# A change to a kernel

A Trainium2 kernel in raw Bass. Each change is traced through the code before it is run; then its result is given, and at the end why.

## The inputs

From the reference program:

~~~python
D_MODEL = 2048
BATCH = 1
SEQ = 256
DEPTH = 1
N_META = 16
GRID_W = 64
ROW_WIN = 8
COL_WIN = 16
NA_HEAD_DIM = 64
NA_WIDTH = D_MODEL // 2
NA_HEADS = NA_WIDTH // NA_HEAD_DIM
SSM_WIDTH = D_MODEL // 2
SSM_GROUP = 16
SSM_GROUPS = SSM_WIDTH // SSM_GROUP
SSM_STATE = 64
DT_MIN = 1e-3
DT_MAX = 1e-1
D_FF = ((8 * D_MODEL // 3 + 255) // 256) * 256
CONV_W = 3
RMS_EPS = 1e-6
IN_SPLITS = [NA_WIDTH, 2 * NA_WIDTH, 3 * NA_WIDTH, 3 * NA_WIDTH + SSM_WIDTH,
             3 * NA_WIDTH + SSM_WIDTH + D_MODEL]
IN_COLS = 3 * NA_WIDTH + SSM_WIDTH + 2 * D_MODEL
kernel_name = "hybrid_natten_s5_convffn_encoder"
_drawn_inputs = setup_inputs
def setup_inputs(seed: int = 0) -> dict:
    key = jax.random.key(seed)
    ks = jax.random.split(key, 24)
    f32 = jnp.float32
    G, N, C = SSM_GROUPS, SSM_STATE, SSM_GROUP
    def nrm(k, shape, scale):
        return jax.random.normal(k, shape, f32) * scale
    n_idx = jnp.arange(N, dtype=f32)
    lam_re = -0.5 + 0.01 * jax.random.normal(ks[5], (DEPTH, 2, G, N), f32)
    lam_im = math.pi * n_idx + 0.01 * jax.random.normal(ks[6], (DEPTH, 2, G, N), f32)
    log_step = jax.random.uniform(ks[7], (DEPTH, 2, G), f32, math.log(DT_MIN), math.log(DT_MAX))
    b_scale = (2.0 * C) ** -0.5
    c_scale = (2.0 * N) ** -0.5
    return {
        "x": nrm(ks[0], (BATCH, SEQ, D_MODEL), 1.0),
        "meta_tokens": nrm(ks[1], (N_META, D_MODEL), 1.0),
        "norm1_g": 1.0 + nrm(ks[2], (DEPTH, D_MODEL), 0.02),
        "w_in": nrm(ks[3], (DEPTH, D_MODEL, IN_COLS), D_MODEL ** -0.5),
        "na_rpb": nrm(ks[4], (DEPTH, NA_HEADS, 2 * ROW_WIN - 1, 2 * COL_WIN - 1), 0.02),
        "ssm_lam_re": lam_re,
        "ssm_lam_im": lam_im,
        "ssm_log_step": log_step,
        "ssm_b_re": nrm(ks[8], (DEPTH, 2, G, N, C), b_scale),
        "ssm_b_im": nrm(ks[9], (DEPTH, 2, G, N, C), b_scale),
        "ssm_c_re": nrm(ks[10], (DEPTH, 2, G, C, N), c_scale),
        "ssm_c_im": nrm(ks[11], (DEPTH, 2, G, C, N), c_scale),
        "ssm_d": nrm(ks[12], (DEPTH, SSM_WIDTH), 1.0),
        "w_glu": nrm(ks[13], (DEPTH, SSM_WIDTH, SSM_WIDTH), SSM_WIDTH ** -0.5),
        "w_proj_na": nrm(ks[14], (DEPTH, NA_WIDTH, D_MODEL), NA_WIDTH ** -0.5),
        "w_proj_ssm": nrm(ks[15], (DEPTH, SSM_WIDTH, D_MODEL), SSM_WIDTH ** -0.5),
        "w_out": nrm(ks[16], (DEPTH, D_MODEL, D_MODEL), D_MODEL ** -0.5),
        "norm2_g": 1.0 + nrm(ks[17], (DEPTH, D_MODEL), 0.02),
        "w_up": nrm(ks[18], (DEPTH, D_MODEL, 2 * D_FF), D_MODEL ** -0.5),
        "conv_w": nrm(ks[19], (DEPTH, CONV_W, D_FF), CONV_W ** -0.5),
        "conv_b": nrm(ks[20], (DEPTH, D_FF), 0.01),
        "w_down": nrm(ks[21], (DEPTH, D_FF, D_MODEL), D_FF ** -0.5),
        "final_g": 1.0 + nrm(ks[22], (D_MODEL,), 0.02),
    }
def setup_inputs(seed=0):
    import zlib
    import numpy as np
    out = dict(_drawn_inputs(seed))
    spreads = {}
    factors = {'norm1_g': 8.0,
     'na_rpb': 23.808,
     'ssm_lam_re': 64.0,
     'ssm_lam_im': 27.286,
     'ssm_log_step': 25.911,
     'ssm_b_re': 39.76,
     'ssm_b_im': 39.432,
     'ssm_c_re': 39.392,
     'ssm_c_im': 39.568,
     'norm2_g': 3.647,
     'conv_b': 23.946,
     'final_g': 7.971}
    for name, (base, spread) in spreads.items():
        noise = np.random.default_rng([zlib.crc32(name.encode()), seed]).standard_normal(out[name].shape)
        drawn = base * np.exp(spread * noise) if base else spread * noise
        out[name] = __import__('jax').numpy.asarray(drawn.astype(out[name].dtype))
    for name, factor in factors.items():
        out[name] = (out[name] * factor).astype(out[name].dtype)
    return out
~~~

## The kernel

This version passes the check below. Parts that the changes do not touch are left out, as marked.

~~~python
import math
from contextlib import ExitStack
import numpy as np
import concourse.bass as bass
from concourse import mybir
D_MODEL = 2048
SEQ = 256
N_META = 16
GRID_W = 64
ROW_WIN = 8
COL_WIN = 16
DH = 64
HEADS = (D_MODEL // 2) // DH
HALF = D_MODEL // 2
GROUP = 16
GROUPS = HALF // GROUP
# ... lines 17 to 22 stand in the diff
LIVE = N_META - 2
NL = L - LIVE
KT = D_MODEL // P
KH = HALF // P
FT = D_FF // P
DEPTH = 4
UNIT = 1024
CB = 256
UKT = UNIT // CB
CHUNK = 4
NCH = L // CHUNK
PAIRS = GROUPS // 2
# ... lines 35 to 49 left out
def encoder_block(nc, x, meta, norm1_g, w_in, rpb, lam_re, lam_im, log_step, b_re, b_im, c_re, c_im,
                  ssm_d, w_glu, w_proj_na, w_proj_ssm, w_out, norm2_g, w_up, conv_w, conv_b, w_down,
                  final_g, out):
    F = mybir.dt.float32
    R = mybir.dt.float32r
# ... lines 55 to 57 left out
    ds = bass.ds
# ... lines 59 to 65 left out
    with ctx:
# ... lines 67 to 81 left out
        vm = nc.alloc_sbuf_tensor_at("v_meta", [N_META, KH, P], F, offset=o_tr)
# ... lines 83 to 95 left out
        X = at("scan_states", 0, [P, NCH + 1, 2 * DIRS, PAIRS])
# ... lines 97 to 103 left out
        stg = at("qkv_stage", o_u + 8704, [P, 2, 2, L])
        vst = at("v_stage", o_u + 8704 + 4352, [P, 3, CB])
# ... lines 106 to 109 left out
        CC = at("c_slots", o_p + 12288, [P, DIRS * PAIRS, 3, GROUP])
# ... lines 111 to 137 left out
        qm = at("q_meta", o_r + 21504, [P, KH, 2])
        km = at("k_meta", o_r + 21568, [P, KH, N_META])
# ... lines 140 to 144 left out
        S = at("scores", o_a + 13472, [P, 2, 2, L])
# ... lines 146 to 163 left out
        ps = ctx.enter_context(nc.psum_tensor("ps", [P, 8, 512], F))
# ... lines 165 to 169 left out
        s_used = sem("unit_consumed")
# ... lines 171 to 175 left out
        s_sq_used = sem("square_tile_summed")
# ... lines 177 to 180 left out
        s_nl = sem("norm_lo_made")
# ... lines 182 to 190 left out
        s_u = sem("u_chunks_ready")
        s_kev = sem("qkv_block_copied")
        s_kst = sem("qk_stored")
        s_vtd = sem("v_block_copied")
        s_vtp = sem("v_transposed")
        s_vcp = sem("v_copied")
        s_vst = sem("v_stored")
# ... lines 198 to 220 left out
        s_nm = sem("row_max_ready")
        s_e = sem("exp_made")
        s_p = sem("probs_ready")
        s_ptps = sem("probs_transposed")
        s_ptsb = sem("probs_copied")
        s_pv = sem("pv_summed")
        s_ah = sem("attn_hi_made")
        s_al = sem("attn_lo_made")
# ... lines 229 to 236 left out
        s_g = sem("gates_made")
# ... lines 238 to 241 left out
        s_mx = sem("mix_made")
        s_mh = sem("mix_hi_made")
        s_ml = sem("mix_lo_made")
        s_h1 = sem("h1_block_added")
        s_c = sem("conv_started")
        s_cd = sem("conv_made")
        s_ge = sem("hidden_gelu_made")
        s_fm = sem("hidden_made")
        s_fh = sem("hidden_hi_made")
        s_fl = sem("hidden_lo_made")
# ... lines 252 to 257 left out
        U_U, U_K, U_V, U_Q, U_G = 0, 16, 32, 48, 64
# ... lines 259 to 264 left out
        ITERS_IN = 2
# ... lines 266 to 270 left out
        def _(sp):
            sp.dma_start(xtok[0:N_META, 0, :], meta).then_inc(s_x, 16)
            sp.dma_start(xtok[N_META:P, 0, :], x[0, 0:P - N_META, :]).then_inc(s_x, 16)
            sp.dma_start(xtok[:, 1, :], x[0, P - N_META:2 * P - N_META, :]).then_inc(s_x, 16)
            sp.dma_start(xtok[0:N_META, 2, :], x[0, 2 * P - N_META:SEQ, :]).then_inc(s_x, 16)
            def load(base_u, k, src):
                if isinstance(base_u, int) and base_u + k < DEPTH:
                    pass
                else:
                    sp.wait_ge(s_lo, base_u + (k - DEPTH + 1))
                dst = slot(raw, k)
                if len(src.shape) == 3:
                    dst = dst.rearrange("p (t c) -> p t c", t=src.shape[1])
                sp.dma_start(dst, src).then_inc(s_raw[k % DEPTH], 16)
# ... lines 285 to 288 left out
            sp.wait_ge(s_xt, KT)
            sp.dma_start(xT_d, x0T[:, :, :].rearrange("p k t -> p (k t)")).then_inc(s_spill, 16)
            with sp.Fori(1, ITERS_IN) as i:
                load_in(U_U, 3 * HALF, i)
            sp.wait_ge(s_pad2, 16)
# ... lines 294 to 296 left out
            for first, col0 in ((U_K, HALF), (U_V, 2 * HALF), (U_Q, 0)):
                with sp.Fori(0, ITERS_IN) as i:
                    load_in(first, col0, i)
            load_in(U_G, 4 * HALF, 0, range(4))
            sp.wait_ge(s_pad3, 16 * GRID_W)
            sp.wait_ge(s_kst, 16 * 16)
            sp.wait_ge(s_vst, 16 * 8)
            sp.wait_ge(s_ysb, PAIRS)
# ... lines 305 to 314 stand in the diff
                                 v_d[0:2 * P, ds(b * P, P)].rearrange("(k p) c -> p k c", p=P)).then_inc(s_qkv[j], 16)
                    sp.dma_start(vs[0:N_META, j, 2, :], v_d[2 * P:L, ds(b * P, P)]).then_inc(s_qkv[j], 16)
                    for hh in range(2):
                        for r in range(QROWS):
                            row = b * (2 * DROWS) + (hh * DROWS + GRID_ROWS - 1 - QROWS - r)
                            sp.dma_start(bi[GRID_W * r:GRID_W * (r + 1), 2 * j + hh, :, :], skew_d[:, ds(row, EWIN), :])\
# ... lines 321 to 330 left out
            sp.wait_ge(s_used, U_PROJ)
            sp.wait_ge(s_spill, 16)
            sp.dma_start(xT[:, :, :].rearrange("p k t -> p (k t)"), xT_d).then_inc(s_xre, 16)
# ... lines 334 to 361 left out
        def norm_lo(pool, which, n):
            with pool.Fori(0, KT // DEPTH) as i:
                for k in range(DEPTH):
                    pool.wait_ge(s_nh, DEPTH * i + (KT * which + k + 1))
                    pool.tensor_tensor(hnl[:, ds(DEPTH * i + k, 1), 0:n].rearrange("p k n -> p (k n)"), tr[:, k, 0:n],
                                       hnh[:, ds(DEPTH * i + k, 1), 0:n].rearrange("p k n -> p (k n)").bitcast(F),
                                       ALU.subtract).then_inc(s_nl, 1)
# ... lines 369 to 383 left out
        def g_make(eng, pair, sl, d, t1, t2):
# ... lines 385 to 394 left out
            eng.tensor_tensor(b, pi.to_broadcast(full), c1.to_broadcast(full), ALU.mult)
            eng.drain()
# ... lines 397 to 402 stand in the diff
            pool.memset(padt[:, :], 0.0)
            pool.drain()
# ... lines 405 to 423 left out
            pool.wait_ge(s_pad1, 16)
            pool.dma_start(pad_d[:, GRID_W - COL_WIN:GRID_W - COL_WIN + RPB_COLS].rearrange("(h d) c -> h d c", h=HEADS),
# ... lines 426 to 432 stand in the diff
                                   stg[:, k, m, 0:n]).then_inc(s_kst, 16)
            def k_or_q(first, blocks_before, dst):
                with pool.Fori(0, ITERS_IN) as i:
# ... lines 436 to 449 stand in the diff
                    pool.dma_start(v_d[2 * P:L, ds(col, CB)], vst[0:N_META, 2, :]).then_inc(s_vst, 16)
            k_or_q(U_Q, 4, q_d)
            pool.wait_ge(s_pd, 1)
            pool.memset(Bm[:, :, :, :, :], 0.0)
            def w_bwd(p, k):
                pool.wait_ge(s_wtp, p + (k - 1)) if not (isinstance(p, int) and p + k < 2) else None
# ... lines 456 to 489 left out
            norm_lo(pool, 1, NL)
            split_loop(pool, lo_unit, U_UP, FT // 4, 16)
# ... lines 492 to 497 stand in the diff
            act.dma_start(drow[:, 0, :], ssm_d[0].rearrange("(q c) -> q c", q=PAIRS)).then_inc(s_par, 16)
            for n, g in enumerate((norm1_g[0], norm2_g[0], final_g)):
                act.dma_start(grow[n * KT:(n + 1) * KT, :], g.rearrange("(k p) -> k p", p=P)).then_inc(s_par, 16)
            for n in range(3):
                act.dma_start(crow[n % 2 * FT:(n % 2 + 1) * FT, n // 2, :],
                              conv_w[0, n].rearrange("(k p) -> k p", p=P)).then_inc(s_par, 16)
            act.dma_start(crow[FT:2 * FT, 1, :], conv_b[0].rearrange("(k p) -> k p", p=P)).then_inc(s_par, 16)
# ... lines 505 to 508 left out
            for r, c in enumerate((c_re, c_im)):
                for d in range(DIRS):
                    act.dma_start(cnat[:, d, :, r, :],
                                  c[0, d].rearrange("(k g) c n -> (g c) k n", k=KH)).then_inc(s_par, 16)
            for k in range(DEPTH):
                hi_unit(act, 0, k)
            def norm_squares(which, lo, n):
                src = xT if which else x0T
                with act.Fori(0, KT // 2) as i:
# ... lines 518 to 524 stand in the diff
                act.activation(rstd[:, 0:n], rstd[:, 0:n], ACT.Sqrt).then_inc(s_sd, 1)
            def norm_hi(which, n):
                with act.Fori(0, KT // DEPTH) as i:
                    for k in range(DEPTH):
                        act.wait_ge(s_nt, DEPTH * i + (KT * which + k + 1))
# ... lines 530 to 541 left out
            for d in range(DIRS):
                for q in range(2):
                    n = 2 * d + q
                    act.wait_ge(s_ctp, n + 1)
                    for h in range(2):
                        hs = slice(64 * h, 64 * h + 64)
                        for sl, part, sign in ((0, 0, 1.0), (1, 1, -1.0), (2, 0, -1.0)):
                            src = ps[64 * part:64 * part + 64, 4 + n % 2, :].rearrange("p (q g c) -> p q g c", g=2, c=GROUP)
                            last = act.activation(CC[hs, d * PAIRS + 16 * q:d * PAIRS + 16 * (q + 1), sl, :],
                                                  src[:, :, h, :], ACT.Copy, scale=sign)
                    last.then_inc(s_ccp, 1)
# ... lines 553 to 567 left out
            def tm_copy(p, k):
# ... lines 569 to 571 left out
                for j in range(CHUNK):
                    lo = (CHUNK - 1 - j) * 2 * GROUP
                    last = act.activation(Tm[32 * j:32 * j + 32, k % 2, :], ps[0:32, 4 + k % 2, lo:lo + P], ACT.Copy)
                last.then_inc(s_tm, 1)
# ... lines 576 to 580 left out
            act.wait_ge(s_ysb, PAIRS)
            act.activation(yT[:, :, LIVE:L], yT[:, :, LIVE:L], ACT.Gelu_apprx_tanh).then_inc(s_yg, 1)
# ... lines 583 to 604 stand in the diff
                att_exp(i, 0)
# ... lines 606 to 617 left out
            act.activation(ptm[:, :], ps[0:N_META, 2, 0:2 * HEADS], ACT.Copy).then_inc(s_m6, 1)
# ... lines 619 to 621 left out
            with act.Fori(0, 8) as i:
                for k in range(2):
                    for n in range(4):
                        hi_unit(act, (U_G + DEPTH) + 8 * i, 4 * k + n)
                    act.wait_ge(s_used, 8 * i + (U_G + 4 * (k + 1)))
                    for m in range(2):
                        last = act.activation(gates[:, ds(4 * i + (2 * k + m), 1), :].rearrange("p k n -> p (k n)"),
                                              ps[:, 2 * k + m, 0:NL], ACT.Sigmoid)
                    last.then_inc(s_g, 1)
            for q in range(2):
                for n in range(4):
                    hi_unit(act, U_GLU + DEPTH, 4 * q + n)
                act.wait_ge(s_used, U_GLU + 4 * (q + 1))
                if q:
                    act.wait_ge(s_z, 4)
                for m in range(4):
                    act.activation(gt[:, m, :], ps[:, 4 * q + m, 0:NL], ACT.Sigmoid).then_inc(s_sg, 1)
# ... lines 639 to 641 left out
            with act.Fori(0, 4) as i:
                for k in range(2):
# ... lines 644 to 654 stand in the diff
                for k in range(2):
                    for n in range(4):
# ... lines 657 to 663 stand in the diff
                                       scale=cvw[:, ds(f + FT, 1)], bias=cvw[:, ds(f + 3 * FT, 1)]).then_inc(s_c, 1)
# ... lines 665 to 676 stand in the diff
            act.wait_ge(s_h2, 1)
# ... lines 678 to 683 stand in the diff
            for j in range(1, CHUNK):
                last = dve.tensor_copy(drow[:, j, :], drow[:, 0, :])
            last.then_inc(s_rows, 1)
            for k in range(KT):
# ... lines 688 to 695 left out
            def norm(which, lo, n):
                dve.wait_ge(s_ss, which + 1)
                dve.tensor_scalar(rstd[:, 0:n], ps[:, 6, 0:n], 1.0 / D_MODEL, EPS, ALU.mult, ALU.add).then_inc(s_var, 1)
                dve.wait_ge(s_sd, which + 1)
                dve.reciprocal(rstd[:, 0:n], rstd[:, 0:n])
                dve.drain()
                src = xT if which else x0T
# ... lines 703 to 710 stand in the diff
                                op0=ALU.mult, op1=ALU.mult).then_inc(s_nt, 1)
# ... lines 712 to 804 left out
            dve.nop().then_inc(s_pd, 1)
            dve.wait_ge(s_spill, 16)
            with dve.Fori(0, ITERS_IN) as i:
                for k in range(2):
                    dve.wait_ge(s_used, 8 * i + (U_U + 4 * (k + 1)))
                    for m in range(2):
                        for b in range(PB):
                            for j in range(CHUNK):
                                src = ps[32 * b:32 * b + 32, 2 * k + m, 0:L].rearrange("p (c j) -> p j c", j=CHUNK)
                                pair = i * (4 * PB) + ((2 * k + m) * PB + b)
# ... lines 815 to 858 stand in the diff
                    dve.wait_ge(s_wtp, p + (k - 1))
                w_make(dve, p + k, k % 2, 0, t1v, t2v).then_inc(s_wd, 1)
                dve.drain()
            def s_copy(p, k):
                dve.wait_ge(s_sps, p + (k + 1))
                dst = X[:, 1:NCH + 1, :, ds(p + k, 1)].rearrange("p c r q -> p (r q) c")
                src = ps[:, 6 + k % 2, 0:4 * NCH].rearrange("p (r c) -> p r c", c=NCH)
                dve.tensor_copy(dst[:, 0:2, :], src[:, 0:2, :])
                dve.tensor_copy(dst[:, 2:4, :], src[:, 2:4, ::-1]).then_inc(s_ssb, 1)
# ... lines 868 to 891 left out
            dve.nop().then_inc(s_scan, 1)
# ... lines 893 to 897 left out
            def y_copy(p, i, k):
                dve.wait_ge(s_yps, p + (k + 1))
                b = k % PB
                for j in range(CHUNK):
                    js = slice(32 * j, 32 * j + 32)
                    dst = yT[32 * b:32 * b + 32, ds(i, 1), :].rearrange("p a (c j) -> p j (a c)", j=CHUNK)[:, j, :]
                    last = dve.scalar_tensor_tensor(
                        out=dst, in0=U[js, ds(p + k, 1), :].rearrange("p a c -> p (a c)"), scalar=drep[js, ds(p + k, 1)],
                        in1=ps[js, 6 + k % 2, 0:NCH], op0=ALU.mult, op1=ALU.add)
                last.then_inc(s_ysb, 1)
# ... lines 908 to 919 left out
            dve.tensor_tensor(ygl[:, :, :], yT[:, :, LIVE:L], ygh[:, :, :].bitcast(F), ALU.subtract).then_inc(s_ygl, 1)
            def att_scores(i, k):
# ... lines 922 to 930 stand in the diff
                    dve.scalar_tensor_tensor(
                        out=S[:, k % 2, t, N_META:L], in0=ps[:, bank + t, N_META:L], scalar=SCALE,
                        in1=bi[:, k, e0:e0 + GRID_ROWS, :].rearrange("p a b -> p (a b)"), op0=ALU.mult, op1=ALU.add)
                dve.tensor_scalar(S[:, k % 2, :, 0:N_META], ps[:, bank:bank + 2, 0:N_META], SCALE, None, ALU.mult)
# ... lines 935 to 937 left out
                dve.tensor_scalar(stat[:, k, 0, :], stat[:, k, 0, :], -1.0, None, ALU.mult).then_inc(s_nm, 1)
            def att_norm(i, k):
# ... lines 940 to 942 left out
                for t in range(2):
                    last = dve.tensor_scalar(S[:, k % 2, t, :], S[:, k % 2, t, :], stat[:, k, 1, t:t + 1], None, ALU.mult)
                last.then_inc(s_p, 1)
            def att_lo(i, j):
                dve.wait_ge(s_ah, 2 * i + (j + 1))
                dve.tensor_tensor(anl[:, ds(2 * i + j, 1), 2:NL].rearrange("p k n -> p (k n)"), ps[:, 6 + j, 0:SEQ],
                                  anh[:, ds(2 * i + j, 1), 2:NL].rearrange("p k n -> p (k n)").bitcast(F),
                                  ALU.subtract).then_inc(s_al, 1)
# ... lines 951 to 978 left out
            dve.tensor_tensor(anl[:, :, 0:2], ps[:, 3, 0:2 * KH].rearrange("p (b t) -> p b t", t=2),
                              anh[:, :, 0:2].bitcast(F), ALU.subtract).then_inc(s_al, 1)
            for n in range(KH):
# ... lines 982 to 984 left out
                dve.tensor_tensor(mt[:, n % 4, :], yT[:, n, LIVE:L], gt[:, n % 4, :], ALU.mult).then_inc(s_z, 1)
                if n % 4 == 3:
# ... lines 987 to 993 stand in the diff
                    dve.wait_ge(s_used, 8 * i + (U_PROJ + 4 * (k + 1)))
                    for m in range(2):
                        f = 4 * i + (2 * k + m)
                        dve.tensor_tensor(mt[:, 2 * k + m, :], ps[:, 4 * k + m, 0:NL],
                                          gates[:, ds(f, 1), :].rearrange("p k n -> p (k n)"), ALU.mult)
                        dve.tensor_tensor(gt[:, 2 * k + m, :], ps[:, 4 * k + 2 + m, 0:NL],
                                          gates[:, ds(f + KT, 1), :].rearrange("p k n -> p (k n)"), ALU.mult)
                    dve.drain()
                    for m in range(2):
                        dve.tensor_tensor(mt[:, 2 * k + m, :], mt[:, 2 * k + m, :], gt[:, 2 * k + m, :], ALU.add).then_inc(s_mx, 1)
# ... lines 1004 to 1010 left out
            with dve.Fori(0, 4) as i:
                for k in range(2):
                    dve.wait_ge(s_used, 8 * i + (U_OUT + 4 * (k + 1)))
                    for m in range(2):
                        h = xT[:, ds(4 * i + (2 * k + m), 1), LIVE:L].rearrange("p k n -> p (k n)")
                        last = dve.tensor_tensor(h, h, ps[:, 2 * k + m, 0:NL], ALU.add)
                    last.then_inc(s_h1, 1)
            norm(1, LIVE, NL)
            with dve.Fori(0, FT // 4) as i:
                for k in range(2):
                    for m in range(2):
# ... lines 1022 to 1024 left out
                        dve.scalar_tensor_tensor(out=c, in0=ps[:, 4 * k + m, 1:NL - 1], scalar=cvw[:, ds(f, 1)], in1=c,
                                                 op0=ALU.mult, op1=ALU.add)
                        dve.drain()
                        dve.scalar_tensor_tensor(out=cv[:, k, m, 0:SEQ - 1], in0=ps[:, 4 * k + m, 3:NL],
                                                 scalar=cvw[:, ds(f + 2 * FT, 1)], in1=cv[:, k, m, 0:SEQ - 1],
# ... lines 1030 to 1036 stand in the diff
                        f = 4 * i + (2 * k + m)
                        dve.wait_ge(s_fh, f + 1)
                        dve.tensor_tensor(al[:, ds(f, 1), :].rearrange("p k n -> p (k n)"), ge[:, k, m, :],
                                          ah[:, ds(f, 1), :].rearrange("p k n -> p (k n)").bitcast(F),
                                          ALU.subtract).then_inc(s_fl, 1)
            dve.wait_ge(s_used, U_END)
            for m in range(0, KT, 2):
                h = xT[:, m:m + 2, N_META:L]
                last = dve.tensor_tensor(h, h, ps[:, m // 2, :].rearrange("p (a b) -> p a b", a=2), ALU.add)
            last.then_inc(s_h2, 1)
            norm(2, N_META, SEQ)
            for k in range(KT):
# ... lines 1049 to 1053 left out
                if k % DEPTH == DEPTH - 1:
                    n = k // DEPTH
                    dve.wait_ge(s_ot, n + 1)
                    for t in range(2):
                        last = dve.tensor_copy(otok[:, t, 512 * n:512 * (n + 1)], ps[:, 2 * (n % 2) + t, :])
                    dve.drain()
# ... lines 1060 to 1065 stand in the diff
                for q in range(units):
                    k = k0 + q
                    pe.wait_ge(s_lo, base_u + (k + 1))
                    for m in range(2):
                        for t in range(UKT):
                            kt = q * UKT + t
                            cols = slice(t * CB + m * P, t * CB + (m + 1) * P)
# ... lines 1073 to 1076 left out
                    ins.then_inc(s_used, 1)
            pe.wait_ge(s_x, 64)
            pe.wait_ge(s_const, 2)
            for k in range(KT):
# ... lines 1081 to 1085 left out
                nc.tensor.transpose(ps[:, k % 4, 2 * P:L], xtok[0:N_META, 2, cs], ident[0:N_META, 0:N_META]).then_inc(s_xtp, 1)
# ... lines 1087 to 1095 left out
            def norm_sums(which, n):
                for k in range(KT):
# ... lines 1098 to 1104 stand in the diff
                d, q = n // 2, n % 2
                if n >= 2:
                    pe.wait_ge(s_ccp, n - 1)
                for b in range(4):
# ... lines 1109 to 1134 stand in the diff
                                                        stg[:, k, m, t * P:(t + 1) * P], ident[:, :])
                                ins = nc.tensor.transpose(ps[0:N_META, 5 + 2 * k, m * P:(m + 1) * P],
                                                          stg[:, k, m, 2 * P:L], ident[:, :])
                            ins.then_inc(s_vtp, 1)
# ... lines 1139 to 1205 left out
            def scores(i, k):
                j, hh = k // 2, k % 2
# ... lines 1208 to 1225 stand in the diff
                                            S[:, k % 2, t, c * P:(c + 1) * P], ident[:, :])
                    ins = nc.tensor.transpose(ps[0:N_META, 2 * (k % 2) + t, L:L + P], S[:, k % 2, t, 2 * P:L], ident[:, :])
# ... lines 1228 to 1236 stand in the diff
                mm(o, vs[:, j, 1, hs], PT[:, k % 2, SEQ:2 * SEQ], start=False, stop=False)
                mm(o, vs[0:N_META, j, 2, hs], PT2[:, k % 2, :], start=False, stop=True).then_inc(s_pv, 1)
            with pe.Fori(0, HEADS // 4) as i:
# ... lines 1240 to 1246 left out
                scores(i, 3)
                probs_t(i, 2)
# ... lines 1249 to 1255 stand in the diff
                ins = mm(ps[0:2, hh, b * N_META:(b + 1) * N_META], qm[hs, b, :], km[hs, b, :], start=True, stop=True)
            ins.then_inc(s_m1, 1)
            pe.wait_ge(s_m4, 1)
            for h in range(HEADS):
                b, hh = h // 2, h % 2
                ins = nc.tensor.transpose(ps[0:N_META, 2, 2 * h:2 * h + 2], sm[:, hh, b, :], ident[0:2, 0:2])
            ins.then_inc(s_m5, 1)
            pe.wait_ge(s_m6, 1)
            for h in range(HEADS):
                b, hh = h // 2, h % 2
# ... lines 1266 to 1296 stand in the diff
                pe.wait_ge(s_lo, base_u + (k + 1))
                xh = ah[:, kt, :] if isinstance(kt, int) else ah[:, ds(kt, 1), :].rearrange("p k n -> p (k n)")
                xl = al[:, kt, :] if isinstance(kt, int) else al[:, ds(kt, 1), :].rearrange("p k n -> p (k n)")
                for m in range(8):
                    g = 8 * (k % 2) + m
                    o = ps[:, g // 2, (g % 2) * SEQ:(g % 2 + 1) * SEQ]
                    cols = slice(m * P, (m + 1) * P)
                    mm(o, slot(whi, k)[:, cols], xh, start=first and g % 2 == 0, stop=False, skip_group_check=True)
# ... lines 1305 to 1311 stand in the diff
                for k in range(4):
                    down(U_DOWN + 4 * i, 2 * i + k // 2, k, False, False)
            for k in range(4):
                down(U_END - 4, FT - 2 + k // 2, k, False, k >= 2)
            norm_sums(2, SEQ)
            for n in range(KT // DEPTH):
                if n >= 2:
                    pe.wait_ge(s_oc, n - 1)
                for k in range(DEPTH):
                    pe.wait_ge(s_nt, 2 * KT + DEPTH * n + k + 1)
# ... lines 1322 to 1343 left out
~~~

## The check

Each version is built for the chip and then run in the instruction-level simulator with its race detector on. The run must end, and the outputs must be finite and agree with the reference within bounds. A version can fail by a data race, a semaphore race, a deadlock, NaN or inf, wrong values, a read of memory that it has not written, or a refusal by the build. The simulator fills memory that was never written with NaN and refuses most reads of bytes that still belong to an earlier tile. The race detector takes semaphore waits and drains, with what follows from them, as order. Queue order serves between TensorE's matmuls and transposes, except in the row-tile case below; on another engine it does not order a compute instruction's write after an earlier compute instruction's read, whatever the distance. It also counts as data races, when nothing orders them, two engines on one PSUM bank and 32-partition quadrant, reads included; two matmuls from different row tiles of one tiling mode into one bank and quadrant; and two Pool instructions in which different Q7 cores both read or both write the same 16 partitions, the cores being counted from each operand's start partition. A wait on an engine's compute instruction covers its earlier compute instructions. Most reads of SBUF or PSUM bytes last written under another tensor's name are refused, padding included.

## Change 1, to the kernel above

~~~diff
--- before.py
+++ after.py
@@ -17,6 +17,7 @@
 STATE = 64
 D_FF = ((8 * D_MODEL // 3 + 255) // 256) * 256
 EPS = 1e-6
+SEED = 3
 DIRS = 2
 P = 128
 L = N_META + SEQ
@@ -305,10 +306,7 @@
             with sp.Fori(0, KH // 2) as i:
                 for j in range(2):
                     b = 2 * i + j
-                    free = 4 * i + (2 * j - 2)
-                    if j == 1:
-                        sp.wait_ge(s_pv, 4 * i)
-                    sp.wait_ge(s_pv, 4 * i)
+                    sp.wait_ge(s_pv, 4 * i + (2 * j - 2 + SEED))
                     sp.dma_start(qs[:, j, :], q_d[ds(b, 1), :, :].rearrange("b p t -> p (b t)")).then_inc(s_qkv[j], 16)
                     sp.dma_start(ks[:, j, :], k_d[ds(b, 1), :, :].rearrange("b p t -> p (b t)")).then_inc(s_qkv[j], 16)
                     sp.dma_start(vs[:, j, 0:2, :],
@@ -397,6 +395,7 @@
             return eng.tensor_tensor(Gn[:, sl, d, :, :], t1[:, :, :], t2[:, :, :], ALU.add)
         @block.gpsimd
         def _(pool):
+            pool.sem_inc(s_nl, SEED)
             pool.memset(ones[:, :], 1.0).then_inc(s_const, 1)
             pool.memset(ident[:, :], 0.0)
             pool.memset(mask[:, :], 0.0)
@@ -426,7 +425,7 @@
                            rpb[0, :, ROW_WIN - GRID_ROWS:ROW_WIN - GRID_ROWS + DROWS, :]).then_inc(s_pad2, 16)
             norm_lo(pool, 0, L)
             split_loop(pool, lo_unit, U_U, ITERS_IN, 8)
-            def store_block(i, k, first, dst):
+            def store_block(i, k, dst):
                 for m in range(2):
                     n = dst.shape[2]
                     pool.dma_start(dst[ds(4 * i + (2 * k + m), 1), :, :].rearrange("b p t -> p (b t)"),
@@ -436,14 +435,14 @@
                     for k in range(2):
                         for n in range(4):
                             lo_unit(pool, (first + DEPTH) + 8 * i, 4 * k + n)
-                        pool.wait_ge(s_kev, 2 * i + (blocks_before + k + 1))
-                        store_block(i, k, first, dst)
+                        pool.wait_ge(s_kev, 2 * i + (blocks_before + k + 1) + SEED)
+                        store_block(i, k, dst)
             k_or_q(U_K, 0, k_d)
             with pool.Fori(0, ITERS_IN) as i:
                 for k in range(8):
                     lo_unit(pool, (U_V + DEPTH) + 8 * i, k)
                 for k in range(2):
-                    pool.wait_ge(s_vcp, 2 * i + (k + 1))
+                    pool.wait_ge(s_vcp, 2 * i + (k + 1) + SEED)
                     col = i * (2 * CB) + k * CB
                     pool.dma_start(v_d[0:2 * P, ds(col, CB)].rearrange("(k p) c -> p k c", p=P),
                                    vst[:, 0:2, :]).then_inc(s_vst, 16)
@@ -492,6 +491,8 @@
             split_loop(pool, lo_unit, U_DOWN, FT // 2 - 1, 4)
         @block.scalar
         def _(act):
+            for seeded in (s_ptsb, s_g, s_ge):
+                act.sem_inc(seeded, SEED)
             act.dma_start(rows[:, 0, :], lam_re[0].rearrange("d (q g) n -> (d q) (g n)", g=2)).then_inc(s_par, 16)
             act.dma_start(rows[:, 1, :], lam_im[0].rearrange("d (q g) n -> (d q) (g n)", g=2)).then_inc(s_par, 16)
             act.dma_start(lst[:, 0:2], log_step[0].rearrange("d (q g) -> (d q) g", g=2)).then_inc(s_par, 16)
@@ -518,7 +519,7 @@
                     for k in range(2):
                         if which == 0:
                             act.wait_ge(s_xt, 2 * i + (k + 1))
-                        act.wait_ge(s_sq_used, 2 * i + (KT * which + k)) if which else act.wait_ge(s_sq_used, 2 * i)
+                        act.wait_ge(s_sq_used, 2 * i + (KT * which + k - 1 + SEED))
                         act.activation(sq[:, k, 0:n], src[:, ds(2 * i + k, 1), lo:lo + n].rearrange("p k n -> p (k n)"),
                                        ACT.Square).then_inc(s_sq, 1)
                 act.wait_ge(s_var, which + 1)
@@ -583,22 +584,22 @@
             act.drain()
             act.activation(ygh[:, :, :], yT[:, :, LIVE:L], ACT.Copy).then_inc(s_ygh, 1)
             def att_exp(i, k):
-                act.wait_ge(s_nm, 4 * i + (k + 1))
+                act.wait_ge(s_nm, 4 * i + (k + 1) + SEED)
                 for t in range(2):
                     last = act.activation(S[:, k % 2, t, :], S[:, k % 2, t, :], ACT.Exp,
                                           bias=stat[:, k, 0, t:t + 1], accum_out=stat[:, k, 1, t:t + 1])
                 last.then_inc(s_e, 1)
             def att_pt(i, k):
-                act.wait_ge(s_ptps, 4 * i + (k + 1))
+                act.wait_ge(s_ptps, 4 * i + (k + 1) + SEED)
                 if k < 2:
-                    act.wait_ge(s_pv, 4 * i)
+                    act.wait_ge(s_pv, 4 * i + SEED)
                 else:
-                    act.wait_ge(s_pv, 4 * i + (k - 1))
+                    act.wait_ge(s_pv, 4 * i + (k - 1) + SEED)
                 act.activation(PT[:, k % 2, :], ps[:, 4 + k % 2, :], ACT.Copy)
                 two = ps[0:N_META, 2 * (k % 2):2 * (k % 2) + 2, L:L + P]
                 act.activation(PT2[:, k % 2, :].rearrange("p (t q) -> p t q", t=2), two, ACT.Copy).then_inc(s_ptsb, 1)
             def att_hi(i, j):
-                act.wait_ge(s_pv, 4 * i + 2 * (j + 1))
+                act.wait_ge(s_pv, 4 * i + 2 * (j + 1) + SEED)
                 act.activation(anh[:, ds(2 * i + j, 1), 2:NL].rearrange("p k n -> p (k n)"), ps[:, 6 + j, 0:SEQ],
                                ACT.Copy).then_inc(s_ah, 1)
             with act.Fori(0, HEADS // 4) as i:
@@ -644,11 +645,11 @@
                     for n in range(4):
                         hi_unit(act, (U_PROJ + DEPTH) + 8 * i, 4 * k + n)
                     for m in range(2):
-                        act.wait_ge(s_mx, 4 * i + (2 * k + m + 1))
+                        act.wait_ge(s_mx, 4 * i + (2 * k + m + 1) + SEED)
                         act.activation(hnh[:, ds(4 * i + (2 * k + m), 1), 0:NL].rearrange("p k n -> p (k n)"),
                                        mt[:, 2 * k + m, :], ACT.Copy).then_inc(s_mh, 1)
             split_loop(act, hi_unit, U_OUT, 4, 8)
-            act.wait_ge(s_h1, KT // 2)
+            act.wait_ge(s_h1, KT // 2 + SEED)
             norm_squares(1, LIVE, NL)
             norm_hi(1, NL)
             with act.Fori(0, FT // 4) as i:
@@ -657,7 +658,7 @@
                         hi_unit(act, (U_UP + DEPTH) + 16 * i, 8 * k + n)
                     act.wait_ge(s_used, 16 * i + (U_UP + 8 * k + 4))
                     if k == 0:
-                        act.wait_ge(s_ge, 4 * i)
+                        act.wait_ge(s_ge, 4 * i + SEED)
                     for m in range(2):
                         f = 4 * i + (2 * k + m)
                         act.activation(cv[:, k, m, :], ps[:, 4 * k + m, 2:NL], ACT.Identity,
@@ -665,12 +666,12 @@
                     for n in range(4, 8):
                         hi_unit(act, (U_UP + DEPTH) + 16 * i, 8 * k + n)
                     if k == 0:
-                        act.wait_ge(s_fl, 4 * i)
+                        act.wait_ge(s_fl, 4 * i + SEED)
                     for m in range(2):
                         act.wait_ge(s_cd, 4 * i + (2 * k + m + 1))
                         act.activation(ge[:, k, m, :], cv[:, k, m, :], ACT.Gelu_apprx_tanh).then_inc(s_ge, 1)
                     for m in range(2):
-                        act.wait_ge(s_fm, 4 * i + (2 * k + m + 1))
+                        act.wait_ge(s_fm, 4 * i + (2 * k + m + 1) + SEED)
                         act.activation(ah[:, ds(4 * i + (2 * k + m), 1), :].rearrange("p k n -> p (k n)"),
                                        ge[:, k, m, :], ACT.Copy).then_inc(s_fh, 1)
             split_loop(act, hi_unit, U_DOWN, FT // 2 - 1, 4)
@@ -678,6 +679,8 @@
             norm_squares(2, N_META, SEQ)
         @block.vector
         def _(dve):
+            for seeded in (s_nm, s_al, s_mx, s_h1, s_fm, s_fl, s_u, s_kev, s_vtd, s_vcp):
+                dve.sem_inc(seeded, SEED)
             dve.wait_ge(s_par, 16 * 19)
             dve.tensor_copy(rows[:, 2, :].rearrange("p (g n) -> p g n", g=2),
                             lst[:, 0:2].unsqueeze(2).to_broadcast([DIRS * PAIRS, 2, STATE]))
@@ -703,8 +706,7 @@
                 if which < 2:
                     with dve.Fori(0, KT // DEPTH) as i:
                         for k in range(DEPTH):
-                            if which or True:
-                                dve.wait_ge(s_nl, DEPTH * i + KT * which)
+                            dve.wait_ge(s_nl, DEPTH * i + (KT * which + SEED))
                             dve.scalar_tensor_tensor(
                                 out=tr[:, k, 0:n], in0=src[:, ds(DEPTH * i + k, 1), lo:lo + n].rearrange("p k n -> p (k n)"),
                                 scalar=gains[:, ds(DEPTH * i + (KT * which + k), 1)], in1=rstd[:, 0:n],
@@ -815,44 +817,41 @@
                                 last = dve.tensor_copy(U[32 * j:32 * j + 32, ds(pair, 1), :].rearrange("p a c -> p (a c)"),
                                                        src[:, j, :])
                     last.then_inc(s_u, 1)
-            def qkv(first, before, lo, n, stored, what):
-                with dve.Fori(0, ITERS_IN) as i:
+            def qkv_blocks(first, n, what, i, start):
+                for k in range(2):
+                    dve.wait_ge(s_used, 8 * i + (first + 4 * (k + 1)))
+                    if what == "v":
+                        dve.wait_ge(s_kst, 128)
+                        dve.wait_ge(s_vtp, 2 * i + SEED)
+                    elif what == "q":
+                        dve.wait_ge(s_vtp, 4 + SEED)
+                        dve.wait_ge(s_kst, 64 * i + 128)
+                    elif not start:
+                        dve.wait_ge(s_kst, 64 * i)
+                    for m in range(2):
+                        dve.tensor_copy(stg[:, k, m, 0:n], ps[:, 2 * k + m, 0:n])
+                        tile = ds(4 * i + (2 * k + m), 1)
+                        if what == "k":
+                            dve.tensor_copy(km[:, tile, :].rearrange("p a b -> p (a b)"), ps[:, 2 * k + m, 0:N_META])
+                        if what == "q":
+                            dve.tensor_copy(qm[:, tile, :].rearrange("p a b -> p (a b)"), ps[:, 2 * k + m, 0:2])
+                    dve.drain()
+                    dve.nop().then_inc(s_vtd if what == "v" else s_kev, 1)
+                if what == "v":
                     for k in range(2):
-                        dve.wait_ge(s_used, 8 * i + (first + 4 * (k + 1)))
-                        if what == "k":
-                            dve.wait_ge(s_kst, 64 * i)
-                        elif what == "v":
-                            dve.wait_ge(s_kst, 128)
-                            dve.wait_ge(s_vtp, 2 * i)
-                        else:
-                            dve.wait_ge(s_vtp, 4)
-                            dve.wait_ge(s_kst, 64 * i + 128)
-                        for m in range(2):
-                            last = dve.tensor_copy(stg[:, k, m, 0:n], ps[:, 2 * k + m, 0:n])
-                            if what == "k":
-                                dve.tensor_copy(km[:, ds(4 * i + (2 * k + m), 1), :].rearrange("p a b -> p (a b)"),
-                                                ps[:, 2 * k + m, 0:N_META])
-                            if what == "q":
-                                dve.tensor_copy(qm[:, ds(4 * i + (2 * k + m), 1), :].rearrange("p a b -> p (a b)"),
-                                                ps[:, 2 * k + m, 0:2])
+                        dve.wait_ge(s_vtp, 2 * i + (k + 1 + SEED))
+                        if k or not start:
+                            dve.wait_ge(s_vst, 64 * i + 32 * k)
+                        dve.tensor_copy(vst[:, 0:2, :], ps[:, 4 + 2 * k, :].rearrange("p (a b) -> p a b", a=2))
+                        dve.tensor_copy(vst[0:N_META, 2, :], ps[0:N_META, 5 + 2 * k, 0:CB])
+                        dve.tensor_copy(vm[:, ds(4 * i + 2 * k, 2), :].rearrange("p a b -> p (a b)"),
+                                        ps[0:N_META, 4 + 2 * k, 0:CB])
                         dve.drain()
-                        dve.nop().then_inc(s_kev if what != "v" else s_vtd, 1)
-                    if what == "v":
-                        for k in range(2):
-                            dve.wait_ge(s_vtp, 2 * i + (k + 1))
-                            if k:
-                                dve.wait_ge(s_vst, 64 * i + 32)
-                            else:
-                                dve.wait_ge(s_vst, 64 * i)
-                            dve.tensor_copy(vst[:, 0:2, :], ps[:, 4 + 2 * k, :].rearrange("p (a b) -> p a b", a=2))
-                            dve.tensor_copy(vst[0:N_META, 2, :], ps[0:N_META, 5 + 2 * k, 0:CB])
-                            dve.tensor_copy(vm[:, ds(4 * i + 2 * k, 2), :].rearrange("p a b -> p (a b)"),
-                                            ps[0:N_META, 4 + 2 * k, 0:CB])
-                            dve.drain()
-                            dve.nop().then_inc(s_vcp, 1)
-            qkv(U_K, 0, 0, L, None, "k")
-            qkv(U_V, 4, 0, L, None, "v")
-            qkv(U_Q, 8, LIVE, NL, None, "q")
+                        dve.nop().then_inc(s_vcp, 1)
+            for first, n, what in ((U_K, L, "k"), (U_V, L, "v"), (U_Q, NL, "q")):
+                qkv_blocks(first, n, what, 0, True)
+                with dve.Fori(1, ITERS_IN) as i:
+                    qkv_blocks(first, n, what, i, False)
             dve.memset(X[:, 0, :, :], 0.0)
             def w_fwd(p, k):
                 if not (isinstance(p, int) and p + k < 2):
@@ -922,9 +921,9 @@
                 dve.wait_ge(s_qk, 4 * i + (k + 1))
                 dve.wait_ge(s_bm, 4 * i + (k + 1))
                 if k < 2:
-                    dve.wait_ge(s_ptps, 4 * i)
+                    dve.wait_ge(s_ptps, 4 * i + SEED)
                 else:
-                    dve.wait_ge(s_ptps, 4 * i + (k - 1))
+                    dve.wait_ge(s_ptps, 4 * i + (k - 1) + SEED)
                 bank = 2 * (k % 2)
                 for t in range(2):
                     e0 = QROWS * (1 - t)
@@ -987,7 +986,7 @@
                     for m in range(n - 3, n + 1):
                         dve.wait_ge(s_zh, m + 1)
                         dve.tensor_tensor(zl[:, m, :], mt[:, m % 4, :], zh[:, m, :].bitcast(F), ALU.subtract).then_inc(s_zl, 1)
-            dve.wait_ge(s_g, 16)
+            dve.wait_ge(s_g, 16 + SEED)
             dve.wait_ge(s_zl, KH)
             with dve.Fori(0, 4) as i:
                 for k in range(2):
@@ -1030,7 +1029,7 @@
                                                  op0=ALU.mult, op1=ALU.add).then_inc(s_cd, 1)
                     dve.wait_ge(s_used, 16 * i + (U_UP + 8 * (k + 1)))
                     for m in range(2):
-                        dve.wait_ge(s_ge, 4 * i + (2 * k + m + 1))
+                        dve.wait_ge(s_ge, 4 * i + (2 * k + m + 1) + SEED)
                         dve.tensor_tensor(ge[:, k, m, :], ge[:, k, m, :], ps[:, 4 * k + 2 + m, 0:SEQ], ALU.mult)\
                            .then_inc(s_fm, 1)
                     for m in range(2):
@@ -1060,6 +1059,8 @@
                     dve.nop().then_inc(s_oc, 1)
         @block.tensor
         def _(pe):
+            for seeded in (s_pv, s_sq_used, s_vtp, s_ptps):
+                pe.sem_inc(seeded, SEED)
             mm = nc.tensor.matmul
             def product(base_u, k0, units, xh, xl, lo, n, banks, kt0=0, last_unit=True):
                 kts = units * UKT
@@ -1098,7 +1099,7 @@
                     pe.wait_ge(s_sq, KT * which + k + 1)
                     ins = mm(ps[:, 6, 0:n], ones[:, :], sq[:, k % 2, 0:n], start=k == 0, stop=k == KT - 1)
                     ins.then_inc(s_sq_used, 1)
-                pe.wait_ge(s_sq_used, KT * (which + 1))
+                pe.wait_ge(s_sq_used, KT * (which + 1) + SEED)
                 pe.nop().then_inc(s_ss, 1)
             norm_sums(0, L)
             for n in range(4):
@@ -1109,26 +1110,26 @@
                     ins = nc.tensor.transpose(ps[:, 4 + n % 2, b * P:(b + 1) * P],
                                               cnat[:, d, 4 * q + b, :, :].rearrange("p r n -> p (r n)"), ident[:, :])
                 ins.then_inc(s_ctp, 1)
-            pe.wait_ge(s_nl, KT)
+            pe.wait_ge(s_nl, KT + SEED)
             for first, lo, n, name in ((U_U, 0, L, "u"), (U_K, 0, L, "k"), (U_V, 0, L, "v"), (U_Q, LIVE, NL, "q")):
                 with pe.Fori(0, ITERS_IN) as i:
                     for k in range(2):
                         if name == "u":
-                            pe.wait_ge(s_u, 2 * i)
+                            pe.wait_ge(s_u, 2 * i + SEED)
                         elif name == "k":
-                            pe.wait_ge(s_u, 4)
-                            pe.wait_ge(s_kev, 2 * i)
+                            pe.wait_ge(s_u, 4 + SEED)
+                            pe.wait_ge(s_kev, 2 * i + SEED)
                         elif name == "v":
-                            pe.wait_ge(s_kev, 4)
-                            pe.wait_ge(s_vtd, 2 * i)
+                            pe.wait_ge(s_kev, 4 + SEED)
+                            pe.wait_ge(s_vtd, 2 * i + SEED)
                         else:
-                            pe.wait_ge(s_vtd, 4)
-                            pe.wait_ge(s_kev, 2 * i + 4)
+                            pe.wait_ge(s_vtd, 4 + SEED)
+                            pe.wait_ge(s_kev, 2 * i + 4 + SEED)
                         product(first + 8 * i, 4 * k, 4, hnh, hnl, lo, n, (2 * k, 2 * k + 1))
                     if name == "v":
                         for k in range(2):
-                            pe.wait_ge(s_vtd, 2 * i + (k + 1))
-                            pe.wait_ge(s_vcp, 2 * i)
+                            pe.wait_ge(s_vtd, 2 * i + (k + 1) + SEED)
+                            pe.wait_ge(s_vcp, 2 * i + SEED)
                             for m in range(2):
                                 for t in range(2):
                                     nc.tensor.transpose(ps[:, 4 + 2 * k, t * CB + m * P:t * CB + (m + 1) * P],
@@ -1208,18 +1209,18 @@
                 if hh == 0:
                     pe.wait_ge(s_qkv[j], 64 * i + 64)
                 if k < 2:
-                    pe.wait_ge(s_nm, 4 * i)
-                    pe.wait_ge(s_ptsb, 4 * i)
+                    pe.wait_ge(s_nm, 4 * i + SEED)
+                    pe.wait_ge(s_ptsb, 4 * i + SEED)
                 else:
-                    pe.wait_ge(s_nm, 4 * i + (k - 1))
-                    pe.wait_ge(s_ptsb, 4 * i + (k - 1))
+                    pe.wait_ge(s_nm, 4 * i + (k - 1) + SEED)
+                    pe.wait_ge(s_ptsb, 4 * i + (k - 1) + SEED)
                 hs = slice(DH * hh, DH * (hh + 1))
                 for t in range(2):
                     ins = mm(ps[:, 2 * hh + t, 0:L], qs[hs, j, 2 + t * P:2 + (t + 1) * P], ks[hs, j, :], start=True, stop=True)
                 ins.then_inc(s_qk, 1)
             def probs_t(i, k):
                 pe.wait_ge(s_p, 4 * i + (k + 1))
-                pe.wait_ge(s_ptsb, 4 * i + (k - 1)) if k >= 2 else pe.wait_ge(s_ptsb, 4 * i)
+                pe.wait_ge(s_ptsb, 4 * i + (k - 1) + SEED) if k >= 2 else pe.wait_ge(s_ptsb, 4 * i + SEED)
                 for t in range(2):
                     for c in range(2):
                         nc.tensor.transpose(ps[:, 4 + k % 2, c * SEQ + t * P:c * SEQ + (t + 1) * P],
@@ -1228,9 +1229,9 @@
                 ins.then_inc(s_ptps, 1)
             def values(i, k):
                 j, hh = k // 2, k % 2
-                pe.wait_ge(s_ptsb, 4 * i + (k + 1))
+                pe.wait_ge(s_ptsb, 4 * i + (k + 1) + SEED)
                 if hh == 0:
-                    pe.wait_ge(s_al, 2 * i)
+                    pe.wait_ge(s_al, 2 * i + SEED)
                 hs = slice(DH * hh, DH * (hh + 1))
                 o = ps[hs, 6 + j, 0:SEQ]
                 mm(o, vs[:, j, 0, hs], PT[:, k % 2, 0:SEQ], start=True, stop=False)
@@ -1249,7 +1250,7 @@
                 values(i, 2)
                 probs_t(i, 3)
                 values(i, 3)
-            pe.wait_ge(s_ptsb, HEADS)
+            pe.wait_ge(s_ptsb, HEADS + SEED)
             for h in range(HEADS):
                 b, hh = h // 2, h % 2
                 hs = slice(DH * hh, DH * (hh + 1))
@@ -1266,31 +1267,31 @@
                 hs = slice(DH * hh, DH * (hh + 1))
                 ins = mm(ps[hs, 3, 2 * b:2 * b + 2], vm[:, b, hs], ptm[:, 2 * h:2 * h + 2], start=True, stop=True)
             ins.then_inc(s_m7, 1)
-            pe.wait_ge(s_al, KH + 1)
+            pe.wait_ge(s_al, KH + 1 + SEED)
             with pe.Fori(0, 8) as i:
                 for k in range(2):
-                    pe.wait_ge(s_g, 2 * i)
+                    pe.wait_ge(s_g, 2 * i + SEED)
                     product(U_G + 8 * i, 4 * k, 4, hnh, hnl, LIVE, NL, (2 * k, 2 * k + 1))
-            pe.wait_ge(s_g, 16)
+            pe.wait_ge(s_g, 16 + SEED)
             pe.wait_ge(s_ygl, 1)
             for k in range(4):
                 product(U_GLU, 2 * k, 2, ygh, ygl, 0, NL, (2 * k, 2 * k + 1))
             pe.wait_ge(s_zl, KH)
             with pe.Fori(0, 4) as i:
                 for k in range(2):
-                    pe.wait_ge(s_mx, 4 * i)
+                    pe.wait_ge(s_mx, 4 * i + SEED)
                     product(U_PROJ + 8 * i, 4 * k, 2, anh, anl, 0, NL, (4 * k, 4 * k + 1))
                     product(U_PROJ + 8 * i, 4 * k + 2, 2, zh, zl, 0, NL, (4 * k + 2, 4 * k + 3))
             pe.wait_ge(s_ml, KT)
             with pe.Fori(0, 4) as i:
                 for k in range(2):
-                    pe.wait_ge(s_h1, 2 * i)
+                    pe.wait_ge(s_h1, 2 * i + SEED)
                     product(U_OUT + 8 * i, 4 * k, 4, hnh, hnl, 0, NL, (2 * k, 2 * k + 1))
             norm_sums(1, NL)
-            pe.wait_ge(s_nl, 2 * KT)
+            pe.wait_ge(s_nl, 2 * KT + SEED)
             with pe.Fori(0, FT // 4) as i:
                 for k in range(2):
-                    pe.wait_ge(s_fm, 4 * i)
+                    pe.wait_ge(s_fm, 4 * i + SEED)
                     product(U_UP + 16 * i, 8 * k, 4, hnh, hnl, 0, NL, (4 * k, 4 * k + 1))
                     product(U_UP + 16 * i, 8 * k + 4, 4, hnh, hnl, 2, SEQ, (4 * k + 2, 4 * k + 3))
             def down(base_u, kt, k, first, final):
@@ -1305,7 +1306,7 @@
                     mm(o, slot(whi, k)[:, cols], xl, start=False, stop=False, skip_group_check=True)
                     ins = mm(o, slot(wlo, k)[:, cols], xh, start=False, stop=final, skip_group_check=True)
                 ins.then_inc(s_used, 1)
-            pe.wait_ge(s_fl, FT)
+            pe.wait_ge(s_fl, FT + SEED)
             for k in range(4):
                 down(U_DOWN, k // 2, k, k < 2, False)
             with pe.Fori(1, FT // 2 - 1) as i:
~~~

### Trace

**Step 1. Hunks in order.**
- `SEED = 3`: a Python constant.
- SP attention loads: two waits on `s_pv` per `j` become one at `4 * i + (2 * j - 2 + SEED)`. It guards `qs`, `ks`, `vs` and `bi`.
- Pool: seeds `s_nl`; `store_block` loses an unused argument; the `s_kev` and `s_vcp` waits shift by 3.
- Act: seeds `s_ptsb`, `s_g`, `s_ge`; the square wait gets a new formula on `s_sq_used`, guarding `sq`; waits on `s_nm`, `s_ptps`, `s_pv`, `s_mx`, `s_h1`, `s_ge`, `s_fl`, `s_fm` shift.
- DVE: seeds ten semaphores; the `s_nl` wait shifts; `qkv` is split into a peeled trip 0 and `Fori(1, ITERS_IN)`, touching `stg`, `km`, `qm`, `vst`, `vm` and PSUM banks 0 to 7; the `s_ptps`, `s_g`, `s_ge` waits shift.
- PE: seeds `s_pv`, `s_sq_used`, `s_vtp`, `s_ptps`; its waits on seeded names shift.

**Step 2. Does each seed come from the engine that later increments the name?**
- PE: `s_pv` on the last `mm` of `values`; `s_sq_used` in `norm_sums`; `s_vtp` on transposes; `s_ptps` in `probs_t`.
- Act: `s_ptsb` in `att_pt`; `s_g` on the sigmoid; `s_ge` on the gelu.
- Pool: `s_nl` in `norm_lo`.
- DVE: `s_nm`, `s_al`, `s_mx`, `s_h1`, `s_fm`, `s_fl`, `s_u` on vector instructions; `s_kev`, `s_vtd`, `s_vcp` on nops after a drain.

All eighteen agree. Each seed is the first thing its engine issues, with no wait before it, so it precedes every later increment of that name and no cycle can hold it back. No seeded name counts DMA completions; `s_kst`, `s_vst` and `s_qkv` stay unseeded, so the multiple-of-16 counting that the Trainium skill's DMA page describes is untouched.

**Step 3. Is a wait on a seeded name left without the shift?** An unshifted one would pass three increments early.
- `s_nl`: DVE `KT * which + SEED`, PE `KT + SEED` and `2 * KT + SEED`.
- `s_sq_used`: Act, and PE `KT * (which + 1) + SEED`.
- `s_u`: PE `2 * i + SEED`, `4 + SEED`. `s_kev`: Pool, and three in PE. `s_vtd`: four in PE. `s_vtp`: three in DVE. `s_vcp`: Pool and PE.
- `s_nm`: Act, and two in `scores`. `s_ptsb`: `scores`, `probs_t`, `values`, `HEADS + SEED`. `s_ptps`: Act, and two in DVE. `s_pv`: SP, `att_pt`, `att_hi`. `s_al`: `2 * i + SEED`, `KH + 1 + SEED`.
- `s_g`: two in PE, one in DVE. `s_mx`: Act and PE. `s_h1`: Act and PE. `s_ge`: Act and DVE. `s_fm`: Act and PE. `s_fl`: Act and PE.

The reverse error, a shift on an unseeded name, could hang. `s_qk`, `s_bm`, `s_e`, `s_p`, `s_ah`, `s_fh`, `s_cd`, `s_zl`, `s_kst` and `s_vst` carry no shift in any printed line. Both directions hold for what is printed; waits inside omitted lines cannot be checked.

**Step 4. SP attention loads: can slot 0 be overwritten too soon?** The new wait is `sp.wait_ge(s_pv, 4 * i + (2 * j - 2 + SEED))`.
- i=0: j=0 waits for 1, j=1 for 3. The seed alone meets both.
- i=1: j=0 waits for 5, two increments past the seed, which are heads 0 and 1 of trip 0. j=1 waits for 7, all four heads.
- i=3: 13 and 15, meaning 10 and 12 heads done.

The old wait was on all four heads for either `j`, so j=0 now loads while heads 2 and 3 are running. `scores` and `values` use `j = k // 2`, so heads 2 and 3 touch `qs[:, 1]`, `ks[:, 1]` and `vs[:, 1]` only. For heads 0 and 1, `values(i, 1)` ends in `.then_inc(s_pv, 1)`, and the check lets that wait cover PE's earlier score reads.

**Step 5. Who else uses the reloaded `bi` slots?** j=0 writes `bi[..., 0 and 1]`; DVE reads `bi[:, k, ...]` in `att_scores`. That read precedes `s_nm`, then the exp and `s_e`, `att_norm` and `s_p`, `probs_t` and `s_ptps`, `att_pt` and `s_ptsb`, then `values` and `s_pv`. Each link is a printed wait, apart from `att_norm`'s own waits at lines 940 to 942. The score reads and `s_nm` are on one engine, in order, so the wait covers them. `att_scores` itself waits `s_bm` at `4 * i + (k + 1)`, so whatever produces `s_bm` for heads 0 and 1 has finished.

Could a later load fill an earlier count? `s_qkv[j]` receives 64 per trip. PE's wait for `64 * i + 64` is passed before `values(i, 2 * j)`, hence before the next DMA into that `j`. No two trips share an open count. The semaphore of the `bi` DMAs is in lines left out.

**Step 6. The square wait.** With t = 2i + k, the count past the seed is `KT * which + t - 1`. `sq[:, k]` was last read by the matmul of tile t-2, whose increment makes the count t-1.
- which=0, t=0: threshold 2, met by the seed. t=1: 3. t=2: 4, so tile 0 has been consumed. t=15: 17, so 14 tiles, index 13.
- which=1, t=0: 18, so 15 increments, ending with tile 14, the last reader of `sq[0]`. t=1: 19, all 16.

The old wait was tighter by one in most trips, but PE waits `s_sq` at `KT * which + k + 1` before reading, and the buffers alternate. The relaxation leaves no open write.

**Step 7. The peeled QKV loop.** `ITERS_IN` is 2.
- "k", i=0: no `s_kst` wait; the old one was for 0. i=1: `s_kst` at 64, all four i=0 stores.
- "v", i=0: 128, and `s_vtp` at 3, the seed. i=1: `s_vtp` at 5, both transposes of trip 0, before `stg` is rewritten.
- "q": `s_vtp` at 7, all four; `s_kst` at 128, then 192.
- `vst`: i=0, k=0 has no wait; then 32, 64 and 96, matching two 16-count DMAs per block. Only one block's stores are in flight at a time.

PE's counterparts: the v transposes wait `s_vtd` at 4, 5 then 6, 7 and `s_vcp` at 3 then 5. DVE's copies wait `s_vtp` at 4, 5 then 6, 7. No cycle closes. In the k, v and q trips banks 0 to 3 are rewritten only after `s_u`, `s_kev` or `s_vtd` of the preceding trip, so PE and DVE stay apart there.

Do slices survive a Python integer? `ds(4 * i + (2 * k + m), 1)` becomes `ds(0, 1)` and so on, and `vm` gets widths of two tiles. Order (k, v, q), extents (`L`, `L`, `NL`) and the copied columns are unchanged.

**Step 8. End counts.** `s_h1`: 2 × 4 = 8 = `KT // 2`, plus 3. `s_g`: 16 plus 3. `s_al`: 8 plus the meta increment, so 9 + 3 = `KH + 1 + SEED`. `s_fl`: `FT` plus 3. `s_ptsb`: 16 plus 3. All are reachable.

**Step 9. Weighing.** No printed line gives a race, a hang or changed arithmetic. The riskiest new access is the early reload of slot 0 by SP, closed by `sp.wait_ge(s_pv, 4 * i + (2 * j - 2 + SEED))` with `j = k // 2`. What remains is an unshifted wait, or a `bi` semaphore, inside omitted lines. The forecast is a pass.

Verdict before the run: it passes the check (chance of passing: 88 in 100).

### Result

The version passed the check.

## Why change 1 passed

A near version failed with a data race:

~~~text
RaceCondition: Single-core race (core 0)
WRITE(qkv_stage_71) without proper synchronization with prior op READ(qkv_stage_71) that updates qk_stored to 16, but this WRITE only waited on qk_stored >= 0. The prior op is SDMA packets on SWDGE queue 0 (qPoolDynamic) engines 0,1,2,3,4,5,6,7,8,9,10,11,12,13,14,15 (#2 on engine 0).
[cut]
~~~

From that version to this one:

~~~diff
--- before.py
+++ after.py
@@ -818,5 +818,5 @@
                                                        src[:, j, :])
                     last.then_inc(s_u, 1)
-            def qkv_blocks(first, n, what, i):
+            def qkv_blocks(first, n, what, i, start):
                 for k in range(2):
                     dve.wait_ge(s_used, 8 * i + (first + 4 * (k + 1)))
@@ -827,5 +827,5 @@
                         dve.wait_ge(s_vtp, 4 + SEED)
                         dve.wait_ge(s_kst, 64 * i + 128)
-                    elif not isinstance(i, int):
+                    elif not start:
                         dve.wait_ge(s_kst, 64 * i)
                     for m in range(2):
@@ -841,5 +841,5 @@
                     for k in range(2):
                         dve.wait_ge(s_vtp, 2 * i + (k + 1 + SEED))
-                        if k or not isinstance(i, int):
+                        if k or not start:
                             dve.wait_ge(s_vst, 64 * i + 32 * k)
                         dve.tensor_copy(vst[:, 0:2, :], ps[:, 4 + 2 * k, :].rearrange("p (a b) -> p a b", a=2))
@@ -850,7 +850,7 @@
                         dve.nop().then_inc(s_vcp, 1)
             for first, n, what in ((U_K, L, "k"), (U_V, L, "v"), (U_Q, NL, "q")):
-                qkv_blocks(first, n, what, 0)
+                qkv_blocks(first, n, what, 0, True)
                 with dve.Fori(1, ITERS_IN) as i:
-                    qkv_blocks(first, n, what, i)
+                    qkv_blocks(first, n, what, i, False)
             dve.memset(X[:, 0, :, :], 0.0)
             def w_fwd(p, k):
~~~

The place that could most easily have broken is the second trip of the "k" projection, where DVE rewrites `stg` while Pool's stores of the first trip may still be reading it. `elif not start:` followed by `dve.wait_ge(s_kst, 64 * i)` protects it. The call `qkv_blocks(first, n, what, i, False)` emits that wait at i=1 for 64: `store_block` adds two stores of 16 for each of two `k`.

The near version chose the wait by `elif not isinstance(i, int)`. Its message says the write to `qkv_stage_71` followed an SWDGE read that raises `qk_stored` to 16, but had waited only on `qk_stored >= 0`. With `ITERS_IN = 2`, `Fori(1, ITERS_IN)` has one trip, so `i` is likely a plain integer there. The test would then drop the wait in the trip that needs it. The differing lines and the message fit this, but the code of `Fori` is not printed. `if k or not start:` restores the matching wait on `s_vst` at 64 for `vst` (that race not run).

The deciding rule comes from the message: a compute instruction's write over bytes that a DMA still reads must be ordered after that DMA's completion. The Trainium skill's DMA page agrees that only the full increment means the transfer is done.

On a chip. No chip run of this version is shown, and a pass in the simulator leaves that open.

The trace in hindsight. The forecast was right. Step 7 decides: "i=1: `s_kst` at 64, all four i=0 stores" is the needed order, though `elif not start:` is not quoted and step 9 ranks the `s_pv` reload as riskier.

Step 1, "two waits on `s_pv` per `j` become one", is false: the old code had one at j=0 and two at j=1.

Step 3, "`s_vtd`: four in PE", is false: there are three, at `2 * i + SEED`, `4 + SEED` and `2 * i + (k + 1) + SEED`. All three are shifted, so its conclusion stands.

Steps 3 and 5 left waits in unprinted lines and the semaphore of the `bi` DMAs open. The pass settles both for the check.

To carry over. When a loop's first trip is peeled so that a buffer-reuse wait can be skipped, check that the condition for skipping names the first trip itself and not the Python type of the loop variable, above all where one trip remains. Then count the completion increments needed before the second trip's write.
